# A change to a kernel

A Trainium2 kernel in raw Bass. Each change is traced through the code before it is run; then its result is given, and at the end why.

## The inputs

From the reference program:

~~~python
D_MODEL = 1024
BATCH = 1
SEQ = 512
DEPTH = 1
N_META = 16
BLOCK = 128
PAD = BLOCK - N_META
WINDOW = 128
A_HEADS = 8
A_KV_HEADS = 2
A_HEAD_DIM = 64
B_HEADS = 8
B_HEAD_DIM = 64
B_Q_RANK = 256
B_KV_RANK = 128
IDX_HEADS = 4
IDX_DIM = 64
TOPK_MAX = 256
N_BUCKETS = 32
MAX_DISTANCE = 128
TOTAL_HEADS = A_HEADS + B_HEADS
D_FF = -(-8 * D_MODEL // (3 * 256)) * 256
EPS = 1e-6
NEG = -1e30
IN_WIDTHS = (A_HEADS * A_HEAD_DIM, A_KV_HEADS * A_HEAD_DIM, A_KV_HEADS * A_HEAD_DIM,
             B_Q_RANK, B_KV_RANK, IDX_HEADS * IDX_DIM, IDX_DIM, IDX_HEADS, 2 * D_MODEL)
IN_SPLITS = tuple(sum(IN_WIDTHS[:i + 1]) for i in range(len(IN_WIDTHS) - 1))
D_IN = sum(IN_WIDTHS)
HEAD_DIM = 64
A_HEADS_2 = D_MODEL // 256
A_V_DIM = 2 * HEAD_DIM
A_WIDTH = A_HEADS_2 * A_V_DIM
B_HEADS_2 = D_MODEL // 128
B_KV_HEADS = max(1, B_HEADS_2 // 4)
B_GROUP = B_HEADS_2 // B_KV_HEADS
B_WIDTH = B_HEADS_2 * HEAD_DIM
D_FF_2 = -(-8 * D_MODEL // (3 * 256)) * 256
VA_W = A_WIDTH
def setup_inputs(seed=0):
    out = dict(first_inputs(seed))
    for name, value in second_inputs(seed + 1).items():
        if name != "x":
            out[name + "_2"] = value
    return out
def setup_inputs(seed=0):
    import zlib
    import numpy as np
    out = dict(_drawn_inputs(seed))
    spreads = {}
    factors = {'b_gates': 8.0,
     'q_norm_g': 8.0,
     'kv_norm_g': 4.826,
     'idx_k_ln_g': 3.27,
     'idx_k_ln_b': 5.704,
     'sinks': 8.0,
     'norm_mix_2': 3.536,
     'lambda_q1_2': 8.0,
     'lambda_k1_2': 3.091,
     'subln_gain_2': 6.679,
     'sink_logits_2': 64.0,
     'norm_ffn_2': 4.061,
     'norm_final_2': 8.052,
     'lambda_q2_2': 8.0,
     'lambda_k2_2': 8.0}
    for name, (base, spread) in spreads.items():
        noise = np.random.default_rng([zlib.crc32(name.encode()), seed]).standard_normal(out[name].shape)
        drawn = base * np.exp(spread * noise) if base else spread * noise
        out[name] = jnp.asarray(drawn.astype(out[name].dtype))
    for name, factor in factors.items():
        out[name] = (out[name] * factor).astype(out[name].dtype)
    return out
~~~

## The kernel

This version passes the check below. Parts that the changes do not touch are left out, as marked.

~~~python
from contextlib import ExitStack
import numpy as np
import concourse.bass as bass
from concourse import mybir
F32 = mybir.dt.float32
F32R = mybir.dt.float32r
BF16 = mybir.dt.bfloat16
I32 = mybir.dt.int32
ACT = mybir.ActivationFunctionType
ALU = mybir.AluOpType
AX_X = mybir.AxisListType.X
P = 128
D = 1024
KD = D // P
SEQ = 512
NB = SEQ // P
META = 16
NKEY = META + SEQ
MC = NB
FF = 2816
NFH = FF // P // 2
HD = 64
NH = 8
EPS = 1e-6
NEG = -1e30
TAKEN = -3e38
TOPK = 128
# ... lines 28 to 31 left out
NEAR = 2 * P
LEN_A = NEAR + P - 1
LEN_B = NKEY + P - 1
WIN2 = 3 * P
# ... lines 36 to 60 left out
PAIRS = {n: s // 2 for n, s, _, _ in PHASES}
LOADS = {n: d for n, _, _, d in PHASES}
PAIR0, LOAD0, AFTER = {}, {}, {}
_pairs = _loads = 0
for _i, (_n, _s, _kc, _d) in enumerate(PHASES):
    PAIR0[_n], LOAD0[_n] = _pairs, _loads
# ... lines 67 to 73 stand in the diff
NROWS = 0
for _n, _s in ROWS:
    ROW[_n] = NROWS
# ... lines 77 to 102 left out
def window2_units():
    for i in range(NB):
        lo, hi = max(i - 1, 0), min(i + 1, NB - 1)
        n = hi - lo + 1
        w, m, bias = (0, n * P, META + P) if i == 0 else (META, 0, 0)
# ... lines 108 to 113 left out
def build(nc, t, out):
    with ExitStack() as ctx:
        def sem(name):
            return ctx.enter_context(nc.semaphore(name))
        base = -(-nc.sbuf_base // 32) * 32
        top = [base]
        size = {F32: 4, F32R: 4, BF16: 2, I32: 4}
        def at(name, shape, offset, dt=F32):
            n = int(np.prod(shape[1:])) * size[dt]
            assert offset + n <= nc.sbuf_usable_end, (name, offset + n - nc.sbuf_usable_end)
            return nc.alloc_sbuf_tensor_at(name, shape, dt, offset=offset), -(-(offset + n) // 32) * 32
        def keep(name, shape, dt=F32):
# ... lines 126 to 129 left out
        wh = keep("wh", [P, 2, NFH * P], F32R)
        wl = keep("wl", [P, 2, NFH * P], F32R)
        R = keep("R", [P, SEQ])
        tmp = keep("tmp", [P, 2, SEQ])
# ... lines 134 to 136 left out
        gvec = keep("gvec", [P, NROWS])
        bhalf = keep("bhalf", [P, 2 * KD])
        kvg = keep("kvg", [P, P])
        ikg = keep("ikg", [P, 2, HD])
        sinkb = keep("sinkb", [P, 2, NH])
# ... lines 142 to 155 left out
        gate0 = top[0]
        gate = keep("gate", [P, 2 * KD, SEQ])
# ... lines 158 to 165 left out
        hn0 = top[0]
        hn = keep("hn", [P, 2, KD, SEQ], F32R)
        oA, o = at("oA", [P, 2, 4, SEQ], hn0, F32R)
        oB, _ = at("oB", [P, 2, 4, SEQ], o, F32R)
        W3, o = at("W3", [P, 3, NKEY], o)
# ... lines 171 to 179 stand in the diff
        qabs, _ = at("qabs", [P, NH, SEQ], ar0)
        biasB, o = at("biasB", [P, NH, NKEY], o)
        akT, o = at("akT", [P, NKEY], o)
        avn, o = at("avn", [P, NB + 1, P], o)
        cT, o = at("cT", [P, NKEY], o)
        cn, o = at("cn", [P, NB + 1, P], o)
# ... lines 186 to 193 stand in the diff
        ikn, o = at("ikn", [P, NB + 1, P], o)
        ikx, o = at("ikx", [P, NB + 1, HD], o)
        iqT, o3 = at("iqT", [P, 2, SEQ], o2)
# ... lines 197 to 204 stand in the diff
        diag, o6 = at("diag", [P, NB, P], o)
        sq, o6 = at("sq", [P, SEQ], o6)
        sqacc, _ = at("sqacc", [P, 2, SEQ], tail)
        hotA, o5 = at("hotA", [BUCKETS + 1, LEN_A], tail)
        hotB, o5 = at("hotB", [BUCKETS + 1, LEN_B], o5)
        fA, o5 = at("fA", [NH, LEN_A], o5)
        assert o5 <= o
        fB, _ = at("fB", [NH, LEN_B], o1)
        qaT, o = at("qaT", [P, 4, SEQ], ar0)
        kaT, o = at("kaT", [P, 4, NKEY], o)
        kbT, o = at("kbT", [P, NKEY], o)
        van, o = at("van", [P, NB + 1, SEQ], o)
        vbn, o = at("vbn", [P, NB + 1, P], o)
        qbT, o = at("qbT", [P, 4, SEQ], o)
        dist, o = at("dist", [P, DIST], o)
        biasD, o = at("biasD", [P, 4, NKEY], o)
        o1 = o
        biasW, o = at("biasW", [P, NH, META + WIN2 + META], o1)
        vaT, o2 = at("vaT", [P, 4, NKEY], o1)
# ... lines 224 to 229 stand in the diff
        ft, o = at("ft", [P, 5, SEQ], o)
        assert o <= tail
        hgf, _ = at("hgf", [P, KD, SEQ], hn0)
        yout, _ = at("yout", [P, 2, D], gate0)
        psL = ctx.enter_context(nc.psum_tensor("psL", [P, 2, 512], F32))
        psS = ctx.enter_context(nc.psum_tensor("psS", [P, 4, 512], F32))
        psT = ctx.enter_context(nc.psum_tensor("psT", [P, 2, 512], F32))
# ... lines 237 to 240 left out
        lo = [sem(f"lo{b}") for b in range(2)]
        mm = [sem(f"mm{b}") for b in range(2)]
        ev = [sem(f"ev{b}") for b in range(2)]
# ... lines 244 to 254 left out
        lg_mm, lg_taken, lg_used = [sem(n) for n in "lg_mm lg_taken lg_used".split()]
        sel_ok, qabs_mm, qabs_ok = [sem(n) for n in "sel_ok qabs_mm qabs_ok".split()]
        th_ok = [sem(f"th_ok{b}") for b in range(2)]
        ph = {}
        for n in ("w1", "la", "df", "w2"):
            ph[n] = {k: sem(f"{n}_{k}") for k in "s neg p pt ptx pv lat o es on".split()}
        oT_mm, oT_taken, o_hi, o_lo = [sem(n) for n in "oT_mm oT_taken o_hi o_lo".split()]
# ... lines 262 to 264 left out
        biasD_ok, biasW_ok, dist_ok, df_sum, y_sq, lam_e = [
            sem(n) for n in "biasD_ok biasW_ok dist_ok df_sum y_sq lam_e".split()]
        fin_gain, fin_t, fin_ok, fin_out = sem("fin_gain"), sem("fin_t"), sem("fin_ok"), [sem("fin_out0"), sem("fin_out1")]
        block = ctx.enter_context(nc.Block())
        def by_rows(w, k0=0, kc=None):
# ... lines 270 to 333 left out
        def _(pool):
# ... lines 335 to 347 left out
            for n, name in enumerate(("lambda_q1_2", "lambda_k1_2", "lambda_q2_2", "lambda_k2_2")):
                pool.dma_start(lam4[:, n, :], bass.AP(tensor=t[name].tensor, offset=0, ap=[[0, P], [1, HD]])).then_inc(lam_in, 16)
# ... lines 350 to 352 left out
            pool.affine_select(out=causal[:], in_=causal[:], compare_op=ALU.is_ge, fill=NEG, base=NKEY - P,
                               pattern=[[-1, NKEY]], channel_multiplier=1).then_inc(zeros, 1)
# ... lines 355 to 361 left out
            def low(name, i, b):
                pool.wait_ge(hi[b], PAIR0[name] + i + 1)
                n = KC[name] * P
                pool.tensor_tensor(wl[:, b, 0:n], stage[:, b, 0:n], wh[:, b, 0:n].bitcast(F32), ALU.subtract).then_inc(lo[b], 1)
            def lows(name):
# ... lines 367 to 372 stand in the diff
                      allow_small_or_imprecise_dtypes=True).then_inc(dist_ok, 1)
            pool.wait_ge(dist_ok, 2)
            pool.memset(biasD[:, :, 0:META], 0.0)
            for i in range(NB):
                if i:
                    pool.wait_ge(ph["df"]["neg"], 8 * i)
# ... lines 379 to 381 left out
                if i == 0:
                    pool.wait_ge(nat_t, 3)
                    pool.wait_ge(dist_ok, 3)
                    pool.memset(biasW[:, :, 0:META], 0.0)
                    pool.memset(biasW[:, :, META + WIN2:], 0.0)
# ... lines 387 to 392 stand in the diff
            act.preload_act_table(ACT.Exp)
            for name, n in ROWS:
                src = t[name].rearrange("a (k p) -> (a k) p", p=P) if len(t[name].shape) == 2 else t[name].rearrange("(k p) -> k p", p=P)
                act.dma_start(rows[ROW[name]:ROW[name] + n, :], src).then_inc(rows_in, 16)
# ... lines 397 to 403 left out
            def high(name, i, b):
                act.wait_ge(w_in[b], 16 * (LOAD0[name] + LOADS[name]) + i * (16 * LOADS[name]))
                if not (name == "kv1" and isinstance(i, int) and i == 0):
                    act.wait_ge(mm[b], PAIR0[name] + i)
                n = KC[name] * P
                act.activation(wh[:, b, 0:n], stage[:, b, 0:n], ACT.Copy).then_inc(hi[b], 1)
            def high_next(name, i, last):
                if not last:
                    high(name, i + 1, 0)
                elif AFTER[name]:
                    high(AFTER[name], 0, 0)
# ... lines 415 to 439 left out
            for k in range(KD):
                act.wait_ge(x_taken, k + 1)
                g = ROW["attn_norm_g"] + k
                act.activation(hn[:, 0, k, :], hT[:, k, :], ACT.Copy, scale=gvec[:, g:g + 1]).then_inc(xhi, 1)
# ... lines 444 to 446 left out
            for k in range(2):
                g = ROW["q_norm_g"] + k
                act.activation(bqg[:, 0, k, :], bqT[:, k, :], ACT.Copy, scale=gvec[:, g:g + 1]).then_inc(bqhi, 1)
            only_high("uq1")
            for u in range(4 * NB):
                K = META + P * (u // 4 + 1)
# ... lines 453 to 455 left out
                src = psS[:, 2 * (u % 2):2 * (u % 2) + 2, :]
                if K > 512:
# ... lines 458 to 477 stand in the diff
                               accum_out=rsum[:, col:col + 1]).then_inc(p["p"], 1)
            def sink_part(p, l, i):
                act.wait_ge(p["es"], 2 * i + 1)
                act.activation(st[:, 3, :], st[:, 2, :], ACT.Exp).then_inc(p["es"], 1)
            def take_pt(p, u, chunks, dst):
                act.wait_ge(p["pt"], u + 1)
                if u >= 2:
# ... lines 485 to 503 stand in the diff
            units = list(latent_units())
            p = ph["la"]
            for j in range(len(units) + 2):
                if j < len(units):
                    softmax_unit(p, j, W3[:, j % 3, 0:units[j][2]], j)
# ... lines 509 to 511 left out
            def branches(l):
                name, m0 = f"br{l}", (l - 1) * KD
                def pair(i, last):
                    high(name, i, 1)
                    high_next(name, i, last)
                    act.wait_ge(mix_ok, m0 + i + 1)
                    act.activation(mix[:, 0, bass.ds(i, 1), :], mix32[:, 2, :], ACT.Copy).then_inc(mix_hi, 1)
# ... lines 519 to 521 left out
            def squares_and_gain(name, norm, grow):
                def chunk(i, b):
# ... lines 524 to 526 left out
                    act.activation(hn[:, 0, bass.ds(2 * i + b, 1), :], hT[:, bass.ds(2 * i + b, 1), :], ACT.Copy,
                                   scale=gvec[:, bass.ds(2 * i + (grow + b), 1)]).then_inc(hg_hi, 1)
                def pair(i, last):
                    high(name, i, 1)
                    chunk(i, 0)
                    high_next(name, i, last)
                    chunk(i, 1)
# ... lines 534 to 536 left out
            def swiglu(name, f0, early=0):
                def pair(i, last, early=False):
                    high(name, i, 1)
                    if early:
                        high_next(name, i, last)
                    act.wait_ge(ev[0], PAIR0[name] + i + 1)
                    act.activation(ft[:, 1, :], ft[:, 0, :], ACT.Tanh, scale=0.5).then_inc(t_ok, 1)
                    if not early:
                        high_next(name, i, last)
                    act.wait_ge(hid_ok, f0 + i + 1)
                    act.activation(hid[:, 0, bass.ds(i, 1), :], ft[:, 4, :], ACT.Copy).then_inc(hid_hi, 1)
# ... lines 548 to 558 left out
            def chunk1(i, b):
                act.wait_ge(ev[b], PAIR0[name] + i + 1)
                act.wait_ge(h_sq2, 2 * i + (squares_cleared(1) + b))
                act.activation(sq[:], hT[:, bass.ds(2 * i + b, 1), :], ACT.Square).then_inc(h_sq, 1)
                act.wait_ge(h_gain, 2 * i + b + 1)
                act.activation(hn[:, 0, bass.ds(2 * i + b, 1), :], hT[:, bass.ds(2 * i + b, 1), :], ACT.Copy,
                               scale=gvec[:, bass.ds(2 * i + (ROW["norm_mix_2"] + b), 1)]).then_inc(hg_hi, 1)
            def pair1(i, last):
                high(name, i, 1)
                chunk1(i, 0)
                high_next(name, i, last)
                chunk1(i, 1)
            with act.Fori(0, PAIRS[name] - 1) as i:
                pair1(i, False)
# ... lines 573 to 579 stand in the diff
                    for m in range(2):
                        softmax_unit(p, 2 * j + m, W6[:, j % 3, m, :], 2 * j + m)
                if j >= 2:
                    take_pt(p, j - 2, [(MC, 0, META)] + [(c, 0, P) for c in range(NB)], PT2[:, j % 2, :])
            act.wait_ge(p["on"], NB)
            for i in range(NB):
                act.wait_ge(y_sq, 2 * i)
                act.activation(sq[:], yn[:, i, :], ACT.Square).then_inc(y_sq, 1)
            heads_high(2, oA)
            units = list(window2_units())
# ... lines 590 to 598 stand in the diff
            branches(2)
            squares_and_gain("out2", 2, ROW["norm_ffn_2"])
            swiglu("gu2a", 2 * NFH, 1)
            only_high("dn2a")
            swiglu("gu2b", 3 * NFH)
            name = "dn2b"
            def chunk2(i, b):
                act.wait_ge(ev[b], PAIR0[name] + i + 1)
                act.wait_ge(h_sq2, 2 * i + (squares_cleared(3) + b))
                act.activation(sq[:], hT[:, bass.ds(2 * i + b, 1), :], ACT.Square).then_inc(h_sq, 1)
                act.activation(hgf[:, bass.ds(2 * i + b, 1), :], hT[:, bass.ds(2 * i + b, 1), :], ACT.Copy,
                               scale=gvec[:, bass.ds(2 * i + (ROW["norm_final_2"] + b), 1)]).then_inc(fin_gain, 1)
# ... lines 611 to 619 left out
        def _(v):
# ... lines 621 to 623 left out
            def low(name, i, b):
                if name in POOL_LOW:
                    return
                v.wait_ge(hi[b], PAIR0[name] + i + 1)
                n = KC[name] * P
                v.tensor_tensor(wl[:, b, 0:n], stage[:, b, 0:n], wh[:, b, 0:n].bitcast(F32), ALU.subtract).then_inc(lo[b], 1)
            def low_next(name, i, last):
                if not last:
                    low(name, i + 1, 0)
                elif AFTER[name]:
                    low(AFTER[name], 0, 0)
            def done(name, i, b):
                v.wait_ge(mm[b], PAIR0[name] + i + 1)
            def pairs(name, pair, first=0):
                if PAIRS[name] - 1 > first:
                    with v.Fori(first, PAIRS[name] - 1) as i:
                        pair(i, False)
                pair(PAIRS[name] - 1, True)
# ... lines 642 to 781 left out
            v.tensor_copy(wukT[:], psS[:, 2, :].rearrange("p (c f) -> p c f", c=4)).then_inc(key_taken, 1)
            v.wait_ge(bcast, 2)
            v.tensor_copy(sq[:], psT[:, 1, :]).then_inc(R_ok, 1)
# ... lines 785 to 791 left out
            for u in range(4 * NB):
                i, h = divmod(u, 4)
                K = META + P * (i + 1)
                v.wait_ge(lg_taken, u + 1)
                if h:
                    v.wait_ge(lg_used, u)
# ... lines 798 to 826 stand in the diff
                v.tensor_scalar(negm[:, col:col + 1], mx[:, col:col + 1], -1.0, None, ALU.mult).then_inc(p["neg"], 1)
            def sink_sum(p, l, i):
                v.wait_ge(p["neg"], NH * (i + 1))
                v.tensor_tensor(st[:, 2, :], sinkb[:, l, :], negm[:, i * NH:(i + 1) * NH], ALU.add).then_inc(p["es"], 1)
            def sink_normed(p, i, dst):
                v.wait_ge(p["es"], 2 * i + 2)
# ... lines 833 to 839 stand in the diff
                    if i < NB:
                        v.wait_ge(oT_mm, NB * m + i + 1)
                        if i >= 2:
                            v.wait_ge(o_lo, NB * m + i - 1)
                        if gain is None:
                            v.tensor_copy(tmp[:, i % 2, :], psS[:, i, :]).then_inc(oT_taken, 1)
                        else:
                            v.tensor_scalar(tmp[:, i % 2, :], psS[:, i, :], gain, 1.0 - LAMBDA0, ALU.mult, ALU.mult).then_inc(oT_taken, 1)
                    if i:
                        v.wait_ge(o_hi, NB * m + i)
                        c = slice((i - 1) * P, i * P)
# ... lines 851 to 858 stand in the diff
                if j < len(units):
                    i, h, _, W, _ = units[j]
# ... lines 861 to 880 stand in the diff
                v.tensor_scalar(qabs[:, h, :], psL[:, h % 2, :], QSCALE, None, ALU.mult).then_inc(qabs_ok, 1)
            units = list(latent_units())
            p = ph["la"]
            for j in range(len(units) + 6):
                if j < len(units):
                    i, h, K, _ = units[j]
                    v.wait_ge(p["s"], j + 1)
                    if j >= 3:
                        v.wait_ge(p["pt"], j - 2)
                    biased(p, j, as_halves(W3[:, j % 3, 0:K], K), two_banks(psS[:, 2 * (j % 2):2 * (j % 2) + 2, :], K),
                           as_halves(biasB[:, h, NKEY - K:NKEY], K), TAKEN, j)
                if j >= 5 and (j - 5) % NH == NH - 1:
# ... lines 893 to 896 left out
                    v.tensor_tensor(on[:, i, :].rearrange("p (h d) -> p h d", h=NH), psL[:, 1, :].rearrange("p (h d) -> p h d", h=NH),
                                    spread(st[:, 5, :], HD), ALU.mult).then_inc(p["on"], 1)
# ... lines 899 to 905 left out
            def branches(l):
                name, m0 = f"br{l}", (l - 1) * KD
                def pair(i, last):
                    low(name, i, 1)
                    done(name, i, 0)
                    v.scalar_tensor_tensor(out=mix32[:, 0, :], in0=gate[:, bass.ds(i, 1), :], scalar=1.0, in1=psL[:, 0, :],
                                           op0=ALU.add, op1=ALU.mult).then_inc(ev[0], 1)
                    low_next(name, i, last)
                    done(name, i, 1)
                    v.scalar_tensor_tensor(out=mix32[:, 1, :], in0=gate[:, bass.ds(i + KD, 1), :], scalar=1.0, in1=psL[:, 1, :],
                                           op0=ALU.add, op1=ALU.mult).then_inc(ev[1], 1)
                    for b in range(2):
                        v.wait_ge(ev[b], PAIR0[name] + i + 1)
                    v.tensor_tensor(mix32[:, 2, :], mix32[:, 0, :], mix32[:, 1, :], ALU.add).then_inc(mix_ok, 1)
                    v.wait_ge(mix_hi, m0 + i + 1)
                    v.tensor_tensor(mix[:, 1, bass.ds(i, 1), :], mix32[:, 2, :], mix[:, 0, bass.ds(i, 1), :].bitcast(F32),
                                    ALU.subtract).then_inc(mix_lo, 1)
# ... lines 923 to 942 left out
                def pair(i, last):
                    low(name, i, 1)
                    chunk(i, 0)
                    low_next(name, i, last)
                    chunk(i, 1)
# ... lines 948 to 954 left out
                def pair(i, last, head=None):
                    low(name, i, 1)
                    if head:
                        new_rms(head[0])
                        diagonals(diag, rs[:, 0:4]).then_inc(diag_ok, 1)
                        low_next(name, i, last)
                        v.wait_ge(bcast, head[1])
                        v.tensor_copy(R[:], psT[:, 1, :]).then_inc(R_ok, 1)
                        v.wait_ge(R_ok, head[1])
                    done(name, i, 0)
                    v.tensor_tensor(ft[:, 0, :], psL[:, 0, :], R[:], ALU.mult).then_inc(ev[0], 1)
                    if not head:
                        low_next(name, i, last)
                    v.wait_ge(t_ok, f0 + i + 1)
                    dv.link(v.scalar_tensor_tensor(out=ft[:, 2, :], in0=ft[:, 1, :], scalar=1.0, in1=ft[:, 0, :], op0=ALU.add, op1=ALU.mult))
                    done(name, i, 1)
                    v.tensor_tensor(ft[:, 3, :], psL[:, 1, :], R[:], ALU.mult).then_inc(ev[1], 1)
                    v.wait_ge(ev[1], PAIR0[name] + i + 1)
                    v.scalar_tensor_tensor(out=ft[:, 4, :], in0=ft[:, 2, :], scalar=0.5, in1=ft[:, 3, :], op0=ALU.mult, op1=ALU.mult).then_inc(hid_ok, 1)
                    v.wait_ge(hid_hi, f0 + i + 1)
                    v.tensor_tensor(hid[:, 1, bass.ds(i, 1), :], ft[:, 4, :], hid[:, 0, bass.ds(i, 1), :].bitcast(F32), ALU.subtract).then_inc(hid_lo, 1)
# ... lines 976 to 989 left out
                def pair(i, last):
                    low(name, i, 1)
                    add_down(name, i, 0)
                    low_next(name, i, last)
                    add_down(name, i, 1)
# ... lines 995 to 1053 left out
            v.tensor_tensor(tmp[:, 0, 0:WIN2], tmp[:, 0, 0:WIN2], dist[:, NEAR:NEAR + WIN2], ALU.add).then_inc(dist_ok, 1)
# ... lines 1055 to 1058 left out
            v.tensor_copy(van[0:META, MC, :], psT[0:META, 0, :]).then_inc(nat_taken, 1)
            v.wait_ge(nat_t, 3)
            v.tensor_copy(vbn[:, 0:NB, :], psS[:, 0, :].rearrange("p (c f) -> p c f", c=NB))
            v.tensor_copy(vbn[0:META, MC, :], psT[0:META, 1, 0:P]).then_inc(nat_taken, 1)
            for name, dst in (("qa2", qaT), ("qb2", qbT)):
                for i in range(2):
                    if i or name == "qb2":
                        low(name, i, 1)
# ... lines 1067 to 1081 stand in the diff
                    i, h = divmod(j, 4)
                    for m in range(2):
                        u = 2 * j + m
                        v.wait_ge(p["s"], u + 1)
                        v.wait_ge(biasD_ok, 4 * i + h + 1)
                        if j >= 3 and m == 0:
                            v.wait_ge(p["pt"], j - 2)
# ... lines 1089 to 1098 left out
                if j >= 4 and (j - 4) % 4 == 3:
                    i = (j - 4) // 4
                    dv.link(v.reciprocal(st[:, 7, 0:4], rsum[:, 8 * i:8 * i + 8:2]))
                    v.wait_ge(p["pv"], 4 * (i + 1))
                    v.tensor_tensor(yn[:, i, :].rearrange("p (h d) -> p h d", h=4), psL[:, i % 2, :].rearrange("p (h d) -> p h d", h=4),
                                    spread(st[:, 7, 0:4], P), ALU.mult).then_inc(p["on"], 1)
# ... lines 1105 to 1107 left out
            v.wait_ge(y_sq, 2 * NB)
            s16 = st[:, 8:10, :].rearrange("p a b -> p (a b)")
            dv.link(v.tensor_scalar(s16, s16, 1.0 / P, EPS, ALU.mult, ALU.add))
            rsqrt(s16, rs[:], 16)
# ... lines 1112 to 1117 stand in the diff
            for j in range(len(units) + 5):
                if j < len(units):
                    i, h, _, n, _, _, b, _ = units[j]
                    W = n + META
# ... lines 1122 to 1132 stand in the diff
            swiglu("gu2a", 2 * NFH, (4, 5))
            down("dn2a")
            swiglu("gu2b", 3 * NFH)
            def last_pair(i, last):
                low("dn2b", i, 1)
# ... lines 1138 to 1153 left out
        def _(pe):
# ... lines 1155 to 1168 left out
            def products(name, x, first=0, meta=None, made=None):
                if made:
                    product(name, first, 0, x, made=made)
                    product(name, first, 1, x)
                    first += 1
                if PAIRS[name] - first > 2:
                    with pe.Fori(first, PAIRS[name]) as i:
                        for b in range(2):
                            product(name, i, b, x, meta=meta)
                else:
                    for i in range(first, PAIRS[name]):
                        for b in range(2):
                            product(name, i, b, x, meta=meta)
# ... lines 1182 to 1244 left out
            for u in range(4 * NB):
                i, h = divmod(u, 4)
                K = META + P * (i + 1)
                r = slice(h % 2 * HD, h % 2 * HD + HD)
                if u >= 2:
                    pe.wait_ge(lg_taken, u - 1)
                q = iqT[r, h // 2, i * P:(i + 1) * P]
                if K > 512:
                    pe.matmul(psS[:, 2 * (u % 2), 0:K // 2], q, ikT[r, 0:K // 2], start=True, stop=True)
                    ins = pe.matmul(psS[:, 2 * (u % 2) + 1, 0:K // 2], q, ikT[r, K // 2:K], start=True, stop=True)
# ... lines 1255 to 1261 stand in the diff
                n = 0
                for c, col, width in chunks:
                    if width == P:
                        ins = pe.transpose(psT[:, 0, n * P:(n + 1) * P], tile[:, col:col + P], ident[:])
                        n += 1
                    else:
                        pe.transpose(psT[0:META, 1, 0:P], tile[:, col:col + META], ident[:])
                ins.then_inc(p["pt"], 1)
            def pieces(chunks, pt):
                n, found = 0, []
                for c, _, width in chunks:
                    if width == P:
# ... lines 1274 to 1288 stand in the diff
                if j < len(units):
                    i, h, k0, W, _ = units[j]
                    r = slice(h // 4 * HD, h // 4 * HD + HD)
# ... lines 1292 to 1313 stand in the diff
                    pe.wait_ge(qabs_ok, h - 1)
                pe.matmul(psL[:, h % 2, :], wukT[r, h // 2, :], qT[r, h // 2, :], start=True, stop=True).then_inc(qabs_mm, 1)
            pe.wait_ge(qabs_ok, NH)
            pe.wait_ge(sel_ok, NB)
            pe.wait_ge(oT_taken, NB)
            pe.wait_ge(o_lo, NB)
            units = list(latent_units())
            p = ph["la"]
            for j in range(len(units) + 5):
                if j < len(units):
                    i, h, K, _ = units[j]
# ... lines 1325 to 1328 left out
                    for bank, k0, k1 in cuts:
                        dst = psS[:, 2 * (j % 2) + bank, 0:k1 - k0]
# ... lines 1331 to 1383 left out
            spread_rms(1, tmp[:, 0, :].rearrange("p (n c) -> p n c", n=NB)).then_inc(bcast, 1)
            products("kv2", hn, first=1, meta=1)
            product("qa2", 0, 0, hn)
            for b in range(2):
                pe.wait_ge(ev[b], PAIR0["qa2"])
# ... lines 1389 to 1393 left out
            product("qa2", 0, 1, hn)
            pe.wait_ge(nat_taken, 2)
            pe.wait_ge(R_ok, 4)
            for c in range(NB):
                pe.transpose(psS[:, 0, c * P:(c + 1) * P], vbT[:, META + c * P:META + (c + 1) * P], ident[:])
# ... lines 1399 to 1407 stand in the diff
            for j in range(16 + 3):
                if j < 16:
                    i, h = divmod(j, 4)
                    for m in range(2):
# ... lines 1412 to 1417 left out
                        pe.matmul(psS[:, 2 * m + 1, 0:NKEY // 2], q, kaT[r, h, NKEY // 2:NKEY], start=True, stop=True).then_inc(p["s"], 1)
# ... lines 1419 to 1421 left out
                if j >= 3:
                    u = j - 3
                    i, h = divmod(u, 4)
                    pe.wait_ge(p["ptx"], u + 1)
                    if h == 0 and i >= 2:
                        pe.wait_ge(p["on"], i - 1)
                    parts = pieces(all_keys, PT2[:, u % 2, :])
                    for n, (pt, c, w) in enumerate(parts):
                        ins = pe.matmul(psL[:, i % 2, h * P:(h + 1) * P], pt, van[0:w, c, h * P:(h + 1) * P], start=n == 0, stop=n == len(parts) - 1)
                    ins.then_inc(p["pv"], 1)
            pe.wait_ge(p["es"], 1)
            heads_out(2, yn)
            pe.wait_ge(oT_taken, 3 * NB)
            pe.wait_ge(o_lo, 3 * NB)
            units = list(window2_units())
            p = ph["w2"]
            for j in range(len(units) + 4):
                if j < len(units):
                    i, h, lo_c, W, wcol, mcol, _, _ = units[j]
                    r = slice(h // 4 * HD, h // 4 * HD + HD)
                    if j >= 2:
                        pe.wait_ge(p["neg"], j - 1)
                    q = qbT[r, h % 4, i * P:(i + 1) * P]
# ... lines 1445 to 1462 stand in the diff
            heads_out(3, yn)
            pe.wait_ge(o_lo, 4 * NB)
            layer_rest(2, 4, 2)
            pe.wait_ge(h_sq2, squares_cleared(3) + KD)
            pe.wait_ge(R_ok, 5)
            sums(sqacc[:, 0, :], 0).then_inc(ssq_mm, 1)
# ... lines 1469 to 1498 left out
~~~

## The check

Each version is built for the chip and then run in the instruction-level simulator with its race detector on. The run must end, and the outputs must be finite and agree with the reference within bounds. A version can fail by a data race, a semaphore race, a deadlock, NaN or inf, wrong values, a read of memory that it has not written, or a refusal by the build. The simulator fills memory that was never written with NaN and refuses most reads of bytes that still belong to an earlier tile.

## Change 1, to the kernel above

~~~diff
--- before.py
+++ after.py
@@ -67,7 +67,7 @@
     AFTER[_n] = PHASES[_i + 1][0] if _i + 1 < len(PHASES) else None
     _pairs += _s // 2
     _loads += _s // 2 * _d
-POOL_LOW = ("br1", "br2")
+POOL_LOW = ("gates1", "br1", "gates2", "br2")
 ROWS = [("attn_norm_g", KD), ("ffn_norm_g", KD), ("final_norm_g", KD), ("norm_mix_2", KD), ("norm_ffn_2", KD),
         ("norm_final_2", KD), ("b_gates", 2 * KD), ("q_norm_g", 2), ("subln_gain_2", 1)]
 ROW = {}
@@ -171,9 +171,9 @@
         PT, o = at("PT", [P, 2, (NB + 1) * P], o)
         lat, o = at("lat", [P, 2, P], o)
         assert o <= top[0]
-        W6, o = at("W6", [P, 3, 2, NKEY], hn0)
+        W6, o = at("W6", [P, 3, 2, NKEY], gate0)
         PT2, o = at("PT2", [P, 2, (NB + 1) * P], o)
-        assert o <= top[0]
+        assert o <= hn0
         ar0 = top[0]
         aqT, o = at("aqT", [P, 4, SEQ], ar0)
         biasA, o = at("biasA", [P, NH, NEAR], o)
@@ -186,8 +186,9 @@
         o1 = o
         bqT, o = at("bqT", [P, 2, SEQ], o)
         bqg, o = at("bqg", [P, 2, 2, SEQ], o, F32R)
-        acc, _ = at("acc", [P, NB, NKEY], o1)
-        o2 = o
+        acc, o = at("acc", [P, NB, NKEY], o1)
+        W3a, o = at("W3a", [P, 3, NEAR], o)
+        o2 = max(o, o1 + 3 * 4 * SEQ * 2)
         bkvT, o = at("bkvT", [P, NKEY], o2)
         ikwT, o = at("ikwT", [P, NKEY], o)
         avT, o = at("avT", [P, NKEY], o)
@@ -197,8 +198,10 @@
         ikT, o3 = at("ikT", [P, NKEY], o3)
         relu, o3 = at("relu", [P, 2, NKEY], o3)
         on, o4 = at("on", [P, NB, SEQ], o2)
-        o = max(o, o3, o4)
+        PTa, o4 = at("PTa", [P, 2, NEAR + P], o4)
+        o = max(o, o3)
         causal, o = at("causal", [P, NKEY], o)
+        assert o4 <= o
         tail = o
         qT, o = at("qT", [P, 4, SEQ], tail)
         selm, _ = at("selm", [P, NB, NKEY], o, BF16)
@@ -224,6 +227,8 @@
         vbT, o2 = at("vbT", [P, NKEY], o2)
         assert max(o, o2) <= tail
         yn, _ = at("yn", [P, NB, SEQ], tail)
+        W3b, o = at("W3b", [P, 3, META + WIN2], ar0)
+        PTb, o = at("PTb", [P, 2, WIN2 + P], o)
         mix, o = at("mix", [P, 2, KD, SEQ], ar0, F32R)
         mix32, _ = at("mix32", [P, 3, SEQ], o)
         hid, o = at("hid", [P, 2, NFH, SEQ], ar0, F32R)
@@ -367,6 +372,7 @@
                 with pool.Fori(0, PAIRS[name]) as i:
                     low(name, i, 0)
                     low(name, i, 1)
+            lows("gates1")
             lows("br1")
             pool.wait_ge(ev[1], PAIR0["kv2"] + 1)
             pool.iota(dist[:], pattern=[[-1, DIST]], base=3 * P, channel_multiplier=1,
@@ -387,6 +393,7 @@
                     for h in range(NH):
                         pool.tensor_scalar(biasW[:, h, META:META + WIN2], tmp[:, 0, 0:WIN2],
                                            -(2.0 ** -(h + 1.0)), None, ALU.mult).then_inc(biasW_ok, 1)
+            lows("gates2")
             lows("br2")
         @block.scalar
         def _(act):
@@ -458,20 +465,19 @@
                     act.activation(relu[:, u % 2, :].rearrange("p (a b) -> p a b", a=2), src[:, :, 0:K // 2], ACT.Relu).then_inc(lg_taken, 1)
                 else:
                     act.activation(relu[:, u % 2, 0:K], src[:, 0, 0:K], ACT.Relu).then_inc(lg_taken, 1)
-            def gates(l):
-                name = f"gates{l}"
-                def take(i, b):
+            def gate_part(l, j):
+                name, s = f"gates{l}", (j - 3) // 2
+                if j >= 3 and j % 2 and s < 2 * KD:
+                    i, b = divmod(s, 2)
                     act.wait_ge(ev[b], PAIR0[name] + i + 1)
-                    bias = bhalf[:, bass.ds(2 * i + b, 1)] if l == 1 else 0.0
-                    act.activation(gate[:, bass.ds(2 * i + b, 1), :], tmp[:, b, :], ACT.Tanh, bias=bias, scale=0.5).then_inc(th_ok[b], 1)
-                def pair(i, last):
-                    high(name, i, 1)
-                    take(i, 0)
-                    high_next(name, i, last)
-                    take(i, 1)
-                with act.Fori(0, PAIRS[name] - 1) as i:
-                    pair(i, False)
-                pair(PAIRS[name] - 1, True)
+                    bias = bhalf[:, s:s + 1] if l == 1 else 0.0
+                    act.activation(gate[:, s, :], tmp[:, b, :], ACT.Tanh, bias=bias, scale=0.5).then_inc(th_ok[b], 1)
+                if j % 2 == 0 and j // 2 < 2 * KD:
+                    i, b = divmod(j // 2, 2)
+                    if b == 0:
+                        high(name, i, 1)
+                    else:
+                        high_next(name, i, i == KD - 1)
             def softmax_unit(p, u, tile, col):
                 act.wait_ge(p["neg"], u + 1)
                 act.activation(tile, tile, ACT.Exp, bias=negm[:, col:col + 1],
@@ -485,19 +491,21 @@
                     act.wait_ge(p["pv"], u - 1)
                 whole = [c for c in chunks if c[2] == P]
                 if any(c[2] == META for c in chunks):
-                    act.activation(dst[0:META, MC * P:NB * P + P], psT[0:META, 1, 0:P], ACT.Copy)
+                    act.activation(dst[0:META, dst.shape[-1] - P:], psT[0:META, 1, 0:P], ACT.Copy)
                 act.activation(dst[:, 0:len(whole) * P], psT[:, 0, 0:len(whole) * P], ACT.Copy).then_inc(p["ptx"], 1)
             def heads_high(m, dst):
                 for i in range(NB):
                     act.wait_ge(oT_taken, NB * m + i + 1)
                     act.activation(dst[:, 0, :, i * P:(i + 1) * P],
                                    tmp[:, i % 2, :].rearrange("p (c q) -> p c q", c=4), ACT.Copy).then_inc(o_hi, 1)
-            gates(1)
             units = list(window1_units())
             p = ph["w1"]
             for j in range(len(units) + 3):
                 if j < len(units):
-                    softmax_unit(p, j, W3[:, j % 3, 0:units[j][3]], j)
+                    softmax_unit(p, j, W3a[:, j % 3, 0:units[j][3]], j)
+                gate_part(1, j)
+                if 2 <= j < len(units) + 2:
+                    take_pt(p, j - 2, units[j - 2][4], PTa[:, j % 2, :])
                 if j >= 3 and (j - 3) % NH == NH - 1:
                     sink_part(p, 0, (j - 3) // NH)
             heads_high(0, oA)
@@ -573,7 +581,6 @@
             pair1(PAIRS[name] - 1, True)
             for name in ("kv2", "qa2", "qb2"):
                 only_high(name)
-            gates(2)
             p = ph["df"]
             for j in range(16 + 2):
                 if j < 16:
@@ -590,9 +597,10 @@
             p = ph["w2"]
             for j in range(len(units) + 3):
                 if j < len(units):
-                    softmax_unit(p, j, W3[:, j % 3, 0:units[j][3] + META], j)
+                    softmax_unit(p, j, W3b[:, j % 3, 0:units[j][3] + META], j)
+                gate_part(2, j)
                 if j >= 2 and j - 2 < len(units):
-                    take_pt(p, j - 2, units[j - 2][7], PT[:, j % 2, :])
+                    take_pt(p, j - 2, units[j - 2][7], PTb[:, j % 2, :])
                 if j >= 3 and (j - 3) % NH == NH - 1:
                     sink_part(p, 1, (j - 3) // NH)
             heads_high(3, oB)
@@ -798,29 +806,23 @@
                 v.scalar_tensor_tensor(out=acc[:, i, 0:K], in0=relu[:, u % 2, 0:K], scalar=iwn[:, i, h:h + 1],
                                        in1=acc[:, i, 0:K] if h else causal[:, NKEY - K:NKEY], op0=ALU.mult, op1=ALU.add).then_inc(lg_used, 1)
             v.wait_ge(lg_used, 4 * NB)
+            def gate_part(l, j):
+                if j >= 2 and j % 2 == 0 and (j - 2) // 2 < 2 * KD:
+                    name, (i, b) = f"gates{l}", divmod((j - 2) // 2, 2)
+                    done(name, i, b)
+                    if l == 2 or i:
+                        v.wait_ge(th_ok[b], KD * (l - 1) + i)
+                    v.tensor_tensor(tmp[:, b, :], psL[:, b, :], R[:], ALU.mult).then_inc(ev[b], 1)
             best = st[:, 9, :]
-            ROUNDS = TOPK // 8 // 4
-            def top_rounds(blk):
+            ROUNDS = TOPK // 8
+            def top_rounds(j):
+                blk, n = divmod(j, ROUNDS // 2)
                 K = META + P * (blk + 1)
-                for _ in range(ROUNDS):
+                for _ in range(2):
                     dv.link(v.max(best, acc[:, blk, 0:K]))
                     dv.link(v.match_replace(acc[:, blk, 0:K], best, acc[:, blk, 0:K], TAKEN))
-            def gate_step(name, i, b, before):
-                done(name, i, b)
-                v.wait_ge(th_ok[b], before + i)
-                v.tensor_tensor(tmp[:, b, :], psL[:, b, :], R[:], ALU.mult).then_inc(ev[b], 1)
-            def gate_pair1(i, last, blk):
-                low("gates1", i, 1)
-                gate_step("gates1", i, 0, 0)
-                top_rounds(blk)
-                low_next("gates1", i, last)
-                gate_step("gates1", i, 1, 0)
-                top_rounds(blk)
-            for blk in range(NB):
-                K = META + P * (blk + 1)
-                gate_pair1(2 * blk, False, blk)
-                gate_pair1(2 * blk + 1, blk == NB - 1, blk)
-                v.tensor_scalar(selm[:, blk, 0:K], acc[:, blk, 0:K], TAKEN / 2, NEG, ALU.is_gt, ALU.mult).then_inc(sel_ok, 1)
+                if n == ROUNDS // 2 - 1:
+                    v.tensor_scalar(selm[:, blk, 0:K], acc[:, blk, 0:K], TAKEN / 2, NEG, ALU.is_gt, ALU.mult).then_inc(sel_ok, 1)
             def biased(p, u, tile, scores, bias, least, col):
                 dv.link(v.tensor_tensor_reduce(out=tile, in0=scores, in1=bias, scale=1.0, scalar=least,
                                                op0=ALU.add, op1=ALU.max, accum_out=mx[:, col:col + 1]))
@@ -833,7 +835,7 @@
                 dv.link(v.tensor_tensor(st[:, 4, :], st[:, 3, :], rsum[:, i * NH:(i + 1) * NH], ALU.add))
                 dv.link(v.reciprocal(st[:, 5, :], st[:, 4, :]))
                 v.wait_ge(p["pv"], NH * (i + 1))
-                v.tensor_tensor(dst[:, i, :].rearrange("p (h d) -> p h d", h=NH), psL[:, i % 2, :].rearrange("p (h d) -> p h d", h=NH),
+                v.tensor_tensor(dst[:, i, :].rearrange("p (h d) -> p h d", h=NH), psS[:, 2 * (i % 2) + 1, :].rearrange("p (h d) -> p h d", h=NH),
                                 spread(st[:, 5, :], HD), ALU.mult).then_inc(p["on"], 1)
             def heads_low(m, dst, gain=None):
                 for i in range(NB + 1):
@@ -851,8 +853,6 @@
                         v.tensor_tensor(dst[:, 1, :, c], tmp[:, (i - 1) % 2, :].rearrange("p (c q) -> p c q", c=4),
                                         dst[:, 0, :, c].bitcast(F32), ALU.subtract).then_inc(o_lo, 1)
             v.wait_ge(bias_in, 32)
-            for b in range(2):
-                v.wait_ge(th_ok[b], KD)
             units = list(window1_units())
             p = ph["w1"]
             for j in range(len(units) + 4):
@@ -861,20 +861,15 @@
                     v.wait_ge(p["s"], j + 1)
                     if j >= 3:
                         v.wait_ge(p["pt"], j - 2)
-                    biased(p, j, W3[:, j % 3, 0:W], psS[:, 2 * (j % 2), 0:W], biasA[:, h, NEAR - W:NEAR], sinkb[:, 0, h:h + 1], j)
+                    biased(p, j, W3a[:, j % 3, 0:W], psS[:, 2 * (j % 2), 0:W], biasA[:, h, NEAR - W:NEAR], sinkb[:, 0, h:h + 1], j)
                     if h == NH - 1:
                         sink_sum(p, 0, i)
-                if 2 <= j < len(units) + 2:
-                    u = j - 2
-                    v.wait_ge(p["pt"], u + 1)
-                    if u >= 2:
-                        v.wait_ge(p["pv"], u - 1)
-                    whole = [c for c in units[u][4] if c[2] == P]
-                    if len(whole) < len(units[u][4]):
-                        v.tensor_copy(PT[0:META, u % 2, MC * P:(MC + 1) * P], psT[0:META, 1, 0:P])
-                    v.tensor_copy(PT[:, u % 2, 0:len(whole) * P], psT[:, 0, 0:len(whole) * P]).then_inc(p["ptx"], 1)
+                    top_rounds(j)
+                gate_part(1, j)
                 if j >= 4 and (j - 4) % NH == NH - 1:
                     sink_normed(p, (j - 4) // NH, on)
+            for b in range(2):
+                v.wait_ge(th_ok[b], KD)
             heads_low(0, oA)
             for h in range(NH):
                 v.wait_ge(qabs_mm, h + 1)
@@ -1067,15 +1062,6 @@
                     take_scaled(name, i, 0, dst[:, 2 * i, :], R[:], QSCALE)
                     low_next(name, i, i == 1)
                     take_scaled(name, i, 1, dst[:, 2 * i + 1, :], R[:], QSCALE)
-            v.wait_ge(biasW_ok, NH)
-            def gate_pair2(i, last):
-                low("gates2", i, 1)
-                gate_step("gates2", i, 0, KD)
-                low_next("gates2", i, last)
-                gate_step("gates2", i, 1, KD)
-            pairs("gates2", gate_pair2)
-            for b in range(2):
-                v.wait_ge(th_ok[b], 2 * KD)
             p = ph["df"]
             for j in range(16 + 4):
                 if j < 16:
@@ -1112,6 +1098,7 @@
             y16 = yn[:].rearrange("p i (h d) -> p (i h) d", h=4)
             v.tensor_tensor(y16, y16, spread(rs[:], P), ALU.mult).then_inc(p["es"], 1)
             g = ROW["subln_gain_2"]
+            v.wait_ge(biasW_ok, NH)
             heads_low(2, oA, gvec[:, g:g + 1])
             units = list(window2_units())
             p = ph["w2"]
@@ -1122,11 +1109,14 @@
                     v.wait_ge(p["s"], j + 1)
                     if j >= 3:
                         v.wait_ge(p["pt"], j - 2)
-                    biased(p, j, W3[:, j % 3, 0:W], psS[:, 2 * (j % 2), 0:W], biasW[:, h, b:b + W], sinkb[:, 1, h:h + 1], j)
+                    biased(p, j, W3b[:, j % 3, 0:W], psS[:, 2 * (j % 2), 0:W], biasW[:, h, b:b + W], sinkb[:, 1, h:h + 1], j)
                     if h == NH - 1:
                         sink_sum(p, 1, i)
+                gate_part(2, j)
                 if j >= 5 and (j - 5) % NH == NH - 1:
                     sink_normed(p, (j - 5) // NH, yn)
+            for b in range(2):
+                v.wait_ge(th_ok[b], 2 * KD)
             heads_low(3, oB)
             branches(2)
             out_project(2, 2, 2 * KD, ROW["norm_ffn_2"])
@@ -1255,7 +1245,17 @@
                 else:
                     ins = pe.matmul(psS[:, 2 * (u % 2), 0:K], q, ikT[r, 0:K], start=True, stop=True)
                 ins.then_inc(lg_mm, 1)
-            products("gates1", hn)
+            def gate_quarter(l, j, half):
+                name, (i, b) = f"gates{l}", divmod(j // 2, 2)
+                k0 = (2 * (j % 2) + half) * (KD // 4)
+                if k0 == 0:
+                    pe.wait_ge(lo[b], PAIR0[name] + i + 1)
+                    pe.wait_ge(ev[b], PAIR0[name] + i)
+                for k in range(k0, k0 + KD // 4):
+                    for n, (w, part) in enumerate(((wh, 0), (wh, 1), (wl, 0))):
+                        ins = pe.matmul(psL[:, b, :], w[:, b, k * P:(k + 1) * P], hn[:, part, k, :], start=k + n == 0, stop=k == KD - 1 and n == 2)
+                if k0 + KD // 4 == KD:
+                    ins.then_inc(mm[b], 1)
             def transposed(p, u, chunks, tile):
                 if u:
                     pe.wait_ge(p["ptx"], u)
@@ -1274,15 +1274,14 @@
                         found.append((pt[:, n * P:(n + 1) * P], c, P))
                         n += 1
                     else:
-                        found.append((pt[0:META, MC * P:(MC + 1) * P], c, META))
+                        found.append((pt[0:META, pt.shape[-1] - P:], c, META))
                 return found
             def heads_out(m, src):
                 for i in range(NB):
                     for c in range(4):
                         ins = pe.transpose(psS[:, i, c * P:(c + 1) * P], src[:, i, c * P:(c + 1) * P], ident[:])
                     ins.then_inc(oT_mm, 1)
-            for b in range(2):
-                pe.wait_ge(ev[b], PAIR0["br1"])
+            pe.wait_ge(lg_taken, 4 * NB)
             units = list(window1_units())
             p = ph["w1"]
             for j in range(len(units) + 3):
@@ -1292,22 +1291,27 @@
                     if j >= 2:
                         pe.wait_ge(p["neg"], j - 1)
                     pe.matmul(psS[:, 2 * (j % 2), 0:W], aqT[r, h % 4, i * P:(i + 1) * P], akT[r, k0:k0 + W], start=True, stop=True).then_inc(p["s"], 1)
+                    gate_quarter(1, j, 0)
                 if 2 <= j < len(units) + 2:
                     pe.wait_ge(p["p"], j - 1)
-                    transposed(p, j - 2, units[j - 2][4], W3[:, (j - 2) % 3, :])
+                    transposed(p, j - 2, units[j - 2][4], W3a[:, (j - 2) % 3, :])
+                if j < len(units):
+                    gate_quarter(1, j, 1)
                 if j >= 3:
                     u = j - 3
                     i, h = units[u][:2]
                     pe.wait_ge(p["ptx"], u + 1)
                     if h == 0 and i >= 2:
                         pe.wait_ge(p["on"], i - 1)
-                    parts = pieces(units[u][4], PT[:, u % 2, :])
+                    parts = pieces(units[u][4], PTa[:, u % 2, :])
                     for n, (pt, c, w) in enumerate(parts):
-                        ins = pe.matmul(psL[:, i % 2, h * HD:(h + 1) * HD], pt, avn[0:w, c, h // 4 * HD:h // 4 * HD + HD],
+                        ins = pe.matmul(psS[:, 2 * (i % 2) + 1, h * HD:(h + 1) * HD], pt, avn[0:w, c, h // 4 * HD:h // 4 * HD + HD],
                                         start=n == 0, stop=n == len(parts) - 1)
                     ins.then_inc(p["pv"], 1)
             pe.wait_ge(p["on"], NB)
             heads_out(0, on)
+            for b in range(2):
+                pe.wait_ge(ev[b], PAIR0["br1"])
             for h in range(NH):
                 r = slice(h % 2 * HD, h % 2 * HD + HD)
                 if h >= 2:
@@ -1399,9 +1403,8 @@
             pe.transpose(psT[0:META, 1, 0:P], vbT[:, 0:META], ident[:]).then_inc(nat_t, 1)
             products("qa2", hn, first=1)
             products("qb2", hn)
-            products("gates2", hn)
             for b in range(2):
-                pe.wait_ge(ev[b], PAIR0["br2"])
+                pe.wait_ge(ev[b], PAIR0["gates2"])
             pe.wait_ge(nat_taken, 3)
             p = ph["df"]
             all_keys = [(MC, 0, META)] + [(c, META + P * c, P) for c in range(NB)]
@@ -1445,18 +1448,21 @@
                     pe.matmul(psS[:, 2 * (j % 2), mcol:mcol + META], q, kbT[r, 0:META], start=True, stop=True)
                     k0 = META + P * lo_c
                     pe.matmul(psS[:, 2 * (j % 2), wcol:wcol + W], q, kbT[r, k0:k0 + W], start=True, stop=True).then_inc(p["s"], 1)
+                    gate_quarter(2, j, 0)
                 if 2 <= j < len(units) + 2:
                     pe.wait_ge(p["p"], j - 1)
-                    transposed(p, j - 2, units[j - 2][7], W3[:, (j - 2) % 3, :])
+                    transposed(p, j - 2, units[j - 2][7], W3b[:, (j - 2) % 3, :])
+                if j < len(units):
+                    gate_quarter(2, j, 1)
                 if 3 <= j < len(units) + 3:
                     u = j - 3
                     i, h = units[u][:2]
                     pe.wait_ge(p["ptx"], u + 1)
                     if h == 0 and i >= 2:
                         pe.wait_ge(p["on"], i - 1)
-                    parts = pieces(units[u][7], PT[:, u % 2, :])
+                    parts = pieces(units[u][7], PTb[:, u % 2, :])
                     for n, (pt, c, w) in enumerate(parts):
-                        ins = pe.matmul(psL[:, i % 2, h * HD:(h + 1) * HD], pt, vbn[0:w, c, h // 4 * HD:h // 4 * HD + HD],
+                        ins = pe.matmul(psS[:, 2 * (i % 2) + 1, h * HD:(h + 1) * HD], pt, vbn[0:w, c, h // 4 * HD:h // 4 * HD + HD],
                                         start=n == 0, stop=n == len(parts) - 1)
                     ins.then_inc(p["pv"], 1)
             pe.wait_ge(p["on"], NB)
~~~

### Trace

1. The hunks, in order:
- `POOL_LOW` gains gates1 and gates2.
- `W6` and `PT2` move from `hn0` to `gate0`.
- `W3a` is new after `acc`; `PTa` after `on`; `causal` may overlap `PTa`.
- `W3b` and `PTb` are new at `ar0`.
- Pool runs `lows("gates1")` and `lows("gates2")`.
- ScalarE `gates(l)` becomes `gate_part(l, j)` inside both window loops, and takes the window-1 PT copies.
- VectorE `gate_part` and `top_rounds(j)` go inside the loops; the `th_ok` waits move; the `biasW_ok` wait moves to before `heads_low(2, ...)`.
- `sink_normed` reads `psS` bank `2*(i%2)+1`.
- TensorE replaces `products("gates1"/"gates2", hn)` with `gate_quarter`, and the pv products move to `psS`.

2. Quarter arithmetic. `k0 = (2 * (j % 2) + half) * (KD // 4)` gives 0, 2 at even j and 4, 6 at odd j. Tile j//2 runs 0 to 15 over 32 units. `start` is true only at k=0, n=0, and `stop` at k=7, n=2; `mm[b]` rises once per tile. Between quarters TensorE writes only `psS` and `psT`, so no other `first_mm` clears the bits of a `psL` bank, which is the PSUM page's per-bank rule in the Trainium skill. This closes.

3. PSUM banks of the windows. Scores use `psS` 0 and 2 (at most 256 columns in window 1 and 400 in window 2). The pv products use banks 1 and 3, 512 columns wide. Block 2 reuses bank 1 after `pe.wait_ge(p["on"], i - 1)`. The new `pe.wait_ge(lg_taken, 4 * NB)` frees `psS` from the indexer's scores before window 1. Closed.

4. Can the interleave deadlock? In window 1, tile 0 finishes at PE j=1. VectorE takes it at j=2 and ScalarE applies Tanh at j=3. ScalarE issues `high(0,1)` at j=0 and `high(1,0)` at j=2, the latter waiting for `mm[0]` at PAIR0+1, reached at PE j=1. PE j=4 needs `lo[0]` for pair 1 and `ev[0]` at PAIR0+1, both fed by j=2 work. At a middle trip, tile 8 (i=4, b=0) starts at PE j=16; its high was issued at ScalarE j=14 and `ev[0]` comes from tile 6 at VectorE j=14. Last: tile 15 ends at PE j=31, is taken at VectorE j=32 (loops of 36 and 37), and at ScalarE j=33 (loop of 35). All fit. Pool's `lows("gates2")` follows biasD waits of at most 24 `neg`, which df supplies without gates2. No cycle appears.

5. Top-k rounds. `ROUNDS // 2` is 8, so blk = j//8 and each step runs two rounds, giving 16 rounds per block as before (four calls of four). `selm` for block 3 is written at j=31, with `sel_ok` reaching 4. PE waits for NB before the latent phase. Closed.

6. New SBUF places in layer 1. `acc` is 4·528·4 = 8448 bytes and `W3a` 3072, ending at o1+11520, below the o2 at o1+12288. It lies over `bqg`, whose uq1 readers precede the indexer scores. `on` ends at o2+8192 and `PTa` at o2+11264. `relu` ends at o2+10432, so `causal` starts there and `PTa` covers its first 832 bytes. Does anyone read `causal` later? The visible reader is the `acc` initialisation, finished by `lg_used` before any `neg`, and ScalarE's PTa copy follows `neg`. A later reader would be in left-out lines; none is printed.

7. Layer 2 windows. `W6` 12672 plus `PT2` 5120 is 17792 bytes, inside the 32768 of `gate`; `gate` is first written in window 2, after df's `on`. `W3b` 4800 plus `PTb` 4096 covers `qaT` and 704 bytes of `kaT`, both dead after df, while `kbT` starts at ar0+16640. The meta piece sits at `shape[-1] - P`: 512 for `PT2` as before, 384 for `PTb`, after at most three whole chunks. Closed.

8. `tmp` and `R`. Window 2's first `tmp[:, 0, :]` write follows `heads_low(2)`, which waited for `o_hi` at every i up to NB. Pool's reads of `tmp` for biasW end at `v.wait_ge(biasW_ok, NH)`, before `heads_low(2)` writes `tmp`. No printed line writes `R` between the layer-2 broadcast and window 2. Closed.

9. `hn` now has to live longer. In layer 1 `heads_high(0, oA)` waits for `oT_taken`, which VectorE raises only after `v.wait_ge(th_ok[b], KD)`; all gates1 products are over by then. In layer 2 the order is df, `heads_high(2, oA)` with `heads_low(2, oA, ...)`, then window 2 with `gate_quarter(2, j, ...)` reading `hn[:, part, k, :]`. Does `oA` overlap `hn`? `oA, o = at("oA", [P, 2, 4, SEQ], hn0, F32R)` is 2·4·512·4 = 16384 bytes from `hn0`. `hn` is `[P, 2, KD, SEQ]`, and `hn[:, 0]` is 8·512·4 = 16384 bytes, also from `hn0`. They are the same bytes.

10. Is the order fixed? ScalarE writes `oA[:, 0]` and increments `o_hi`; VectorE writes `oA[:, 1]` and increments `o_lo`. PE does `pe.wait_ge(o_lo, 3 * NB)` before its window-2 loop, so the overwrite is finished before the first gates2 matmul. This is ordered, not a race. Earlier, all readers of `hn` (kv2, qa2, qb2) were done before df. The bytes are written and finite, so no NaN fill is read. No printed line rewrites `hn` in between: the next gain into `hn` is in `squares_and_gain("out2", ...)`, after `branches(2)`.

11. Effect. gates2 multiplies its weights by the high and low parts of the differential attention output instead of the high part of the gained hidden state, while `hn[:, 1]` still holds the old low part. All sixteen gate tiles take Tanh of an unrelated sum. `branches(2)` multiplies each branch by `1 + gate`, so layer 2's mix is wrong throughout, and stays finite since Tanh is bounded.

12. Weighing. The synchronisation of the interleave closes and the unseen `causal` use remains only a possibility. The clobbered `hn[:, 0]` is met on every schedule, and is fully ordered by `o_lo`. The forecast is a run that ends with finite outputs that differ from the reference beyond the bounds.

Verdict before the run: it gives wrong values (chance of passing: 4 in 100).

### Result

The version read memory that it had not written, or went out of bounds.

~~~text
RuntimeError: Attempt to read data for sbuf tensor hn_85 (id: 42) accessed memory that's potentially conflicting with
  - oA_86 (line 124, 
~~~

## Trying a fix

Step 9 found this fault. The read tile `hn_85` (id 42) is `hn`; the conflicting `oA_86` is its alias `oA`, whose line 124 lies in `at`, before the text is cut. One repair delays `oA` past gates2, keeping both attention outputs separate until then.

~~~diff
--- before.py
+++ after.py
@@ -217,4 +217,5 @@
         kaT, o = at("kaT", [P, 4, NKEY], o)
         kbT, o = at("kbT", [P, NKEY], o)
+        yn2, _ = at("yn2", [P, NB, SEQ], o)
         van, o = at("van", [P, NB + 1, SEQ], o)
         vbn, o = at("vbn", [P, NB + 1, P], o)
@@ -593,5 +594,4 @@
                 act.wait_ge(y_sq, 2 * i)
                 act.activation(sq[:], yn[:, i, :], ACT.Square).then_inc(y_sq, 1)
-            heads_high(2, oA)
             units = list(window2_units())
             p = ph["w2"]
@@ -604,4 +604,5 @@
                 if j >= 3 and (j - 3) % NH == NH - 1:
                     sink_part(p, 1, (j - 3) // NH)
+            heads_high(2, oA)
             heads_high(3, oB)
             branches(2)
@@ -1098,7 +1099,5 @@
             y16 = yn[:].rearrange("p i (h d) -> p (i h) d", h=4)
             v.tensor_tensor(y16, y16, spread(rs[:], P), ALU.mult).then_inc(p["es"], 1)
-            g = ROW["subln_gain_2"]
             v.wait_ge(biasW_ok, NH)
-            heads_low(2, oA, gvec[:, g:g + 1])
             units = list(window2_units())
             p = ph["w2"]
@@ -1115,7 +1114,9 @@
                 gate_part(2, j)
                 if j >= 5 and (j - 5) % NH == NH - 1:
-                    sink_normed(p, (j - 5) // NH, yn)
+                    sink_normed(p, (j - 5) // NH, yn2)
             for b in range(2):
                 v.wait_ge(th_ok[b], 2 * KD)
+            g = ROW["subln_gain_2"]
+            heads_low(2, oA, gvec[:, g:g + 1])
             heads_low(3, oB)
             branches(2)
@@ -1434,7 +1435,4 @@
                     ins.then_inc(p["pv"], 1)
             pe.wait_ge(p["es"], 1)
-            heads_out(2, yn)
-            pe.wait_ge(oT_taken, 3 * NB)
-            pe.wait_ge(o_lo, 3 * NB)
             units = list(window2_units())
             p = ph["w2"]
@@ -1467,5 +1465,8 @@
                     ins.then_inc(p["pv"], 1)
             pe.wait_ge(p["on"], NB)
-            heads_out(3, yn)
+            heads_out(2, yn)
+            pe.wait_ge(oT_taken, 3 * NB)
+            pe.wait_ge(o_lo, 3 * NB)
+            heads_out(3, yn2)
             pe.wait_ge(o_lo, 4 * NB)
             layer_rest(2, 4, 2)
~~~

`heads_low(2, ...)` now follows both `th_ok` waits for `2 * KD`, so `oA` is written after the last gates2 read of `hn`. `yn` keeps the differential output; `yn2` takes 8192 of the 10240 bytes of `van`, dead after the differential products. Counts for m = 2 and 3 keep their order on all three engines. The main risk is an ordering that the removed waits before window 2 supplied; `es` and `biasW_ok` should cover it. A pass is likely. Chance of passing: 83 in 100.

The patched version passed the check.

The patched version passed, which confirms the fault and shows that no second one in the checked run stood behind it; it was not run on a chip. The patch cures the fault rather than quieting the check: gates2 reads `hn` before `oA` replaces it. It keeps the interleave and gives up the m = 2 head pass ahead of window 2. The hunks were not tested singly. The last printed read of `van` is in the differential products; that no left-out line reads it later rests on the passing run.

## Why change 1 failed

The deciding rule is the check's: most reads, under the old name, of bytes that now belong to another tensor are refused, even where semaphores order the accesses. Before the change, `products("gates2", hn)` stood ahead of the differential phase, so every gate product had read `hn` before the m = 2 heads were written. A chip would be harmed too: the semaphore orders the overwrite first, so the gates would be computed from attention output. That is not run.

The trace in hindsight. Steps 9 and 10 reached the true pair and order, but the category was wrong. Step 10 says "The bytes are written and finite, so no NaN fill is read", and step 12 forecasts a run that ends with finite outputs. That leaves out the check's second refusal, of a read of bytes that "still belong to an earlier tile". The run stops at that read and no output is compared. Step 11's wrong gate values describe what a machine without the ownership check would compute, not run.

Step 6 left a later reader of `causal` open; the patched version retains that `PTa` placement and passes. Recounting steps 6, 7 and 9 gives the same sizes: 832 bytes of overlap, 704 bytes into `kaT`, and 16384 bytes for `oA`.

To carry over. When a phase is moved later past writes to an overlay, compare every buffer it still reads with the offsets written in between. If the name that last wrote the bytes differs from the name that reads them, this simulator refuses most such reads even when semaphores order the two and the values are finite.
